# A change to a kernel

A Trainium2 kernel in raw Bass. Each change is traced through the code before it is run; then its result is given, and at the end why.

## The inputs

From the reference program:

~~~python
D_MODEL = 1024
BATCH = 1
SEQ = 256
DEPTH = 1
CHUNK = 64
N_MEM = 256
EPS = 1e-6
ROPE_THETA = 10000.0
RET_HEADS = 4
RET_DK = 64
RET_DV = 128
SWA_HEADS = 4
SWA_KV_HEADS = 2
SWA_DH = 64
SWA_WINDOW = 128
SWA_WIN_CHUNKS = SWA_WINDOW // CHUNK
MEM_HEADS = 4
MEM_DH = 64
N_EXPERTS = 32
TOP_K = 4
D_EXPERT = D_MODEL
SWIGLU_LIMIT = 7.0
SWIGLU_ALPHA = 1.702
MOE_BLOCK = 256
RET_QK_W = RET_HEADS * RET_DK
RET_V_W = RET_HEADS * RET_DV
SWA_Q_W = SWA_HEADS * SWA_DH
SWA_KV_W = SWA_KV_HEADS * SWA_DH
MEM_Q_W = MEM_HEADS * MEM_DH
MEM_KV_W = 2 * MEM_HEADS * MEM_DH
MIX_WIDTH = RET_V_W + SWA_Q_W + MEM_Q_W
IN_SPLITS = (RET_QK_W, RET_QK_W, RET_V_W, RET_V_W, SWA_Q_W, SWA_KV_W, SWA_KV_W, MEM_Q_W)
IN_WIDTH = RET_QK_W * 2 + RET_V_W * 2 + SWA_Q_W + SWA_KV_W * 2 + MEM_Q_W
kernel_name = "hybrid_retention_swa_memory_moe_block"
_drawn_inputs = setup_inputs
def setup_inputs(seed: int = 0) -> dict:
    key = jax.random.key(seed)
    ks = jax.random.split(key, 24)
    f32 = jnp.float32
    nrm = lambda k, shape, s: jax.random.normal(k, shape, f32) * s
    gain = lambda k, shape: 1.0 + 0.02 * jax.random.normal(k, shape, f32)
    x = jax.random.normal(ks[0], (BATCH, SEQ, D_MODEL), f32)
    mem = jax.random.normal(ks[1], (BATCH, N_MEM, D_MODEL), f32)
    offsets = jax.random.randint(ks[2], (BATCH, 1), 0, 64, dtype=jnp.int32) * CHUNK
    positions = (offsets + jnp.arange(SEQ, dtype=jnp.int32)[None, :]).astype(jnp.int32)
    return {
        "x": x,
        "mem": mem,
        "positions": positions,
        "g_mix": gain(ks[3], (DEPTH, D_MODEL)),
        "g_mem": gain(ks[4], (DEPTH, D_MODEL)),
        "w_in": nrm(ks[5], (DEPTH, D_MODEL, IN_WIDTH), D_MODEL ** -0.5),
        "w_mem_kv": nrm(ks[6], (DEPTH, D_MODEL, MEM_KV_W), D_MODEL ** -0.5),
        "swa_q_gain": gain(ks[7], (DEPTH, SWA_DH)),
        "swa_k_gain": gain(ks[8], (DEPTH, SWA_DH)),
        "swa_sinks": nrm(ks[9], (DEPTH, SWA_HEADS), 0.5),
        "mem_q_gain": gain(ks[10], (DEPTH, MEM_DH)),
        "mem_k_gain": gain(ks[11], (DEPTH, MEM_DH)),
        "w_out": nrm(ks[12], (DEPTH, MIX_WIDTH, D_MODEL), MIX_WIDTH ** -0.5),
        "g_ffn": gain(ks[13], (DEPTH, D_MODEL)),
        "w_router": nrm(ks[14], (DEPTH, D_MODEL, N_EXPERTS), D_MODEL ** -0.5),
        "b_router": nrm(ks[15], (DEPTH, N_EXPERTS), 0.01),
        "w_up": nrm(ks[16], (DEPTH, N_EXPERTS, D_MODEL, 2 * D_EXPERT), D_MODEL ** -0.5),
        "b_up": nrm(ks[17], (DEPTH, N_EXPERTS, 2 * D_EXPERT), 0.01),
        "w_down": nrm(ks[18], (DEPTH, N_EXPERTS, D_EXPERT, D_MODEL), D_EXPERT ** -0.5),
        "b_down": nrm(ks[19], (DEPTH, N_EXPERTS, D_MODEL), 0.01),
    }
def setup_inputs(seed=0):
    import zlib
    import numpy as np
    out = dict(_drawn_inputs(seed))
    spreads = {}
    factors = {'g_mem': 7.977,
     'swa_q_gain': 19.191,
     'swa_k_gain': 27.685,
     'swa_sinks': 8.0,
     'mem_q_gain': 6.196,
     'mem_k_gain': 5.577,
     'b_up': 36.727,
     'b_down': 42.49,
     'g_ffn': 4.505,
     'b_router': 7.242}
    for name, (base, spread) in spreads.items():
        noise = np.random.default_rng([zlib.crc32(name.encode()), seed]).standard_normal(out[name].shape)
        drawn = base * np.exp(spread * noise) if base else spread * noise
        out[name] = __import__('jax').numpy.asarray(drawn.astype(out[name].dtype))
    for name, factor in factors.items():
        out[name] = (out[name] * factor).astype(out[name].dtype)
    return out
~~~

## The kernel

This version passes the check below. Parts that the changes do not touch are left out, as marked.

~~~python
from contextlib import ExitStack
import numpy as np
import concourse.bass as bass
from concourse import mybir
P = 128
CHUNK = 64
EPS = 1e-6
ROPE_THETA = 10000.0
RET_HEADS, RET_DV = 4, 128
SWA_HEADS, SWA_KV_HEADS = 4, 2
MEM_HEADS = 4
DH = 64
# ... lines 13 to 20 left out
RING = 12
SLOT_COLS = 4096
# ... lines 23 to 72 left out
def layer_kernel(nc, x, mem, x_turned, mem_turned, positions, w_mq, w_in, w_mem_kv, small_params, w_out_rows, w_router, w_moe, b_up,
                 b_down, constants, out):
    _, S, D = x.shape
    E = w_router.shape[2]
    F = b_up.shape[2] // 2
    TILES = S // P
    KD = D // P
    KF = F // P
    PAIRS = E // 2
    BLOCKS = S // SLOTS
    N = 512
    MQ_BANKS = RV_BANKS = RET_O_BANKS = (2, 7)
    MIXED_BANKS = (0, 1, 3, 4)
    HEAD_BANKS = (5, 6, 0, 1)
# ... lines 87 to 93 stand in the diff
    MIX_CHUNKS = 8
    UP_CHUNKS = KD
    DOWN_CHUNKS = KF // 2
    PAIR_CHUNKS = UP_CHUNKS + DOWN_CHUNKS
# ... lines 98 to 109 stand in the diff
    GAIN_COLS = 3 * KD
    FILLING = 8
    with ExitStack() as ctx:
        def sb(name, shape, dt=F32):
            return ctx.enter_context(nc.sbuf_tensor(name, shape, dt))
        def sem(name):
            return ctx.enter_context(nc.semaphore(name))
        psum = ctx.enter_context(nc.psum_tensor("psum", [P, 8, N], F32))
        everything = sb("everything", [P, RING * SLOT_COLS + 7896])
        count_i = everything[0:1, RING * SLOT_COLS + 7895:].bitcast(I32)
        ring = everything[:, 0:RING * SLOT_COLS].rearrange("p (s c) -> p s c", s=RING)
        at = [RING * SLOT_COLS]
        def carve(cols):
# ... lines 123 to 127 left out
        def taken(slot, *widths):
            at, parts = slot * SLOT_COLS, []
# ... lines 130 to 132 left out
            assert at <= (slot + 1) * SLOT_COLS
# ... lines 134 to 137 left out
        bup_rows = carve(N)
# ... lines 139 to 141 left out
        place = tiles(carve(TILES * (BLOCKS * E + 2)))
# ... lines 143 to 149 left out
        XT_cols, early_half, sig = carve(KD * P), carve(KF * P + D), carve(N)
        actT_cols, Y = early_half[:, 0:KF * P], early_half[:, KF * P:]
        XT, actT = (a.rearrange("p (k s) -> p k s", k=KD) for a in (XT_cols, actT_cols))
        glu, lin = Y[:, 0:N], Y[:, N:2 * N]
# ... lines 154 to 170 left out
        ones, before = borrowed(sel_and_gated[:, TILES * P:], P, P)
# ... lines 172 to 178 left out
        w_group = [everything[:, n * SLOT_COLS:(n + 1) * SLOT_COLS] for n in (1, 2, 3, 9)]
        w_mem = everything[:, 10 * SLOT_COLS:11 * SLOT_COLS]
# ... lines 181 to 186 left out
        hT_and_gains = everything[:, 12 * SLOT_COLS - KD * S:12 * SLOT_COLS + GAIN_COLS]
# ... lines 188 to 204 left out
        slots = [ring[:, s, :] for s in range(RING)]
# ... lines 206 to 243 left out
        two_in = [sem(f"two_in{d}") for d in range(TWOS)]
        early_half_in, second_half_in = sem("early_half_in"), sem("second_half_in")
# ... lines 246 to 249 left out
        half_used = sem("half_used")
        slot_used = sem("slot_used")
# ... lines 252 to 257 left out
        memT_ready, hT_ready = sem("memT_ready"), sem("hT_ready")
        mkv_done, mv_ready, mk_ready = sem("mkv_done"), sem("mv_ready"), sem("mk_ready")
        mq_done, mq_ready = sem("mq_done"), sem("mq_ready")
        swa_done, swa_qk_ready, sv_ready = sem("swa_done"), sem("swa_qk_ready"), sem("sv_ready")
        rqk_done, rqk_ready = sem("rqk_done"), sem("rqk_ready")
        rv_done, rv_ready = sem("rv_done"), sem("rv_ready")
        rg_done, rg_sig, rg_ready = sem("rg_done"), sem("rg_sig"), sem("rg_ready")
        turnedA, turnsA_ready = sem("turnedA"), sem("turnsA_ready")
        turnedB, turnsB_ready = sem("turnedB"), sem("turnsB_ready")
        mem_scored, mem_max_ready, mem_exp, memP_ready = (
            sem("mem_scored"), sem("mem_max_ready"), sem("mem_exp"), sem("memP_ready"))
        swa_scored, swa_max_ready, swa_exp, swaP_ready = (
            sem("swa_scored"), sem("swa_max_ready"), sem("swa_exp"), sem("swaP_ready"))
# ... lines 271 to 277 stand in the diff
        mixed, x2_ready = sem("mixed"), sem("x2_ready")
        h2_turned, h2T_ready, routed, top_ready, top_exp = (
            sem("h2_turned"), sem("h2T_ready"), sem("routed"), sem("top_ready"), sem("top_exp"))
        chosen_ready, gates_ready, placed, count_ready = (
            sem("chosen_ready"), sem("gates_ready"), sem("placed"), sem("count_ready"))
        gates_turned, counted = sem("gates_turned"), sem("counted")
        sel_first = sem("sel_first")
# ... lines 285 to 290 stand in the diff
        up_read = sem("up_read")
        gatesT_ready, bdown_used = sem("gatesT_ready"), sem("bdown_used")
        gated_turned, back_ready = sem("gated_turned"), sem("back_ready")
        act_turned, actT_ready = sem("act_turned"), sem("actT_ready")
        y_half = sem("y_half")
        down_half, y_ready, combined, y_added = sem("down_half"), sem("y_ready"), sem("combined"), sem("y_added")
        def pair_used(q):
            return q * PAIR_CHUNKS + (MIX_CHUNKS + PAIR_CHUNKS)
        def last_half_in(n, i):
            if n == 0:
                return ((two_in[4],), (odd_in[4],), (two_in[5],), (quarters_in[0],))[i]
            return ((tenth_half_in,), (quarters_in[1],), (quarters_in[2],), (quarters_in[3], last_quarter_in))[i]
        block = ctx.enter_context(nc.Block())
        def overflowing(eng):
            eng.wait_ge(count_ready, 1)
# ... lines 306 to 310 left out
        def x_piece(i):
            return slice((KD - FIRST_PIECES[i + 1]) * S, (KD - FIRST_PIECES[i]) * S + (0 if i else GAIN_COLS))
        @block.sync
        def _(sp):
            for i, (k0, k1) in enumerate(zip(FIRST_PIECES, FIRST_PIECES[1:])):
                if i > 0:
                    sp.dma_start(hT_and_gains[:, x_piece(i)], x_turned[:, x_piece(i)]).then_inc(xT_in[i], 16)
                part = slice((KD - k1) * N, (KD - k0) * N)
                sp.dma_start(w_group[3][:, part], w_in[3, :, part]).then_inc(swa_w_in[i], 16)
# ... lines 320 to 324 left out
            sp.dma_start(slots[0][:, 0:2048], w_mq).then_inc(w_mq_in, 16)
# ... lines 326 to 338 left out
            def two_of_pair(p, d):
                return two_chunks(p * (TWOS // 2) + d // 2)[:, d % 2 * 2 * SLOT_COLS:(d % 2 + 1) * 2 * SLOT_COLS]
            def chunk(n):
                return w_moe[n // 4, :, n % 4 * SLOT_COLS:(n % 4 + 1) * SLOT_COLS]
            def first_chunk(j):
                sp.dma_start(slots[j], chunk(j)).then_inc(two_in[j // 2], 16)
            sp.wait_ge(slot_used, 3)
            for n in range(2):
                sp.dma_start(w_out[n], w_out_rows[n]).then_inc(w_out_in[n], 16)
            first_chunk(4)
            sp.wait_ge(squares["mem"], TILES)
            sp.dma_start(slots[0][:, 0:2 * F], chunk(0)[:, 0:2 * F]).then_inc(two_in[0], 16)
            sp.wait_ge(decay_ready, RET_HEADS)
            sp.wait_ge(mk_ready, TILES)
            sp.dma_start(early_half, chunk(0)[:, 2 * F:4 * F]).then_inc(early_half_in, 16)
            sp.dma_start(slots[0][:, 2 * F:4 * F], chunk(PAIR_CHUNKS)[:, 2 * F:4 * F]).then_inc(second_half_in, 16)
# ... lines 355 to 365 stand in the diff
            sp.wait_ge(slot_used, MIX_CHUNKS - 1)
            first_chunk(9)
            for i, (lo, hi) in enumerate(LATE_PIECES):
                if hi < SLOT_COLS // 2 + 1 and i == len(LATE_PIECES) - 1:
                    sp.wait_ge(mixed, 2 * TILES)
                else:
                    sp.wait_ge(half_used, i + 1)
                sp.dma_start(slots[LATE_SLOT][:, lo:hi], chunk(LATE_SLOT)[:, lo:hi]).then_inc(two_in[LATE_SLOT // 2], 16)
            for half in range(2):
                part = slice(half * SLOT_COLS // 2, (half + 1) * SLOT_COLS // 2)
# ... lines 376 to 381 stand in the diff
                for arrived in (odd_in[d],) if d < TWOS - 1 else (tenth_half_in, *quarters_in):
                    sp.sem_inc(arrived, 16)
# ... lines 384 to 409 stand in the diff
                    if d < single:
                        for i, done in enumerate((two_in[d], odd_in[d])):
                            if i >= begun[d]:
                                wait_used(q, 2 * d + i)
                                sp.dma_start(slots[2 * d + i], chunk(q * PAIR_CHUNKS + 2 * d + i)).then_inc(done, 16)
                    else:
                        wait_used(q, 2 * d + 1)
                        sp.dma_start(two_slots[d], two_of_pair(p, d)).then_inc(two_in[d], 16)
                        credit(d)
            def pair_in_thirds(q, p):
                for g in range(TWOS // 2):
                    d = 2 * g
                    wait_used(q, 2 * d + 3)
                    sp.dma_start(four_slots[g], two_chunks(p * (TWOS // 2) + g)).then_inc(two_in[d], 16)
                    sp.sem_inc(two_in[d + 1], 16)
                    credit(d)
                    credit(d + 1)
            def pair_before_last():
                q = PAIRS - 2
                for i, done in enumerate((two_in[0], odd_in[0])):
                    wait_used(q, i)
                    sp.dma_start(slots[i], chunk(q * PAIR_CHUNKS + i)).then_inc(done, 16)
                for d in range(1, TWOS - 2):
                    wait_used(q, 2 * d + 1)
                    sp.dma_start(two_slots[d], two_of_pair(q, d)).then_inc(two_in[d], 16)
                    credit(d)
                for j, done in zip(range(UP_CHUNKS, PAIR_CHUNKS), (two_in[4], odd_in[4], two_in[5], quarters_in[0])):
                    wait_used(q, j)
                    sp.dma_start(slots[j], chunk(q * PAIR_CHUNKS + j)).then_inc(done, 16)
                for arrived in (tenth_half_in, *quarters_in[1:]):
                    sp.sem_inc(arrived, 16)
            def last_pair():
                q = PAIRS - 1
                for j in range(UP_CHUNKS):
                    wait_used(q, j)
                    done = (odd_in if j % 2 else two_in)[j // 2]
                    sp.dma_start(slots[j], chunk(q * PAIR_CHUNKS + j)).then_inc(done, 16)
                for n in range(2):
                    for i in range(DOWN_CHUNKS):
                        j = UP_CHUNKS + i
# ... lines 450 to 452 left out
                        size = SLOT_COLS // 2 // len(arrived)
                        for k, done in enumerate(arrived):
                            first = n * SLOT_COLS // 2 + k * size
                            part = slice(first, first + size)
                            sp.dma_start(slots[j][:, part], chunk(q * PAIR_CHUNKS + j)[:, part]).then_inc(done, 16)
            def store_result():
                for n in range(2):
                    for t in range(TILES):
                        sp.wait_ge(y_added, 2 * n + t + 1)
                        sp.dma_start(out[0, t * P:(t + 1) * P, n * N:(n + 1) * N], xy[:, t, n * N:(n + 1) * N]
# ... lines 463 to 512 left out
        def _(act):
# ... lines 514 to 524 left out
            for k in range(KD):
                nc.scalar.activation(memT[:, k], memT[:, k], ACT.Copy, scale=norm_gain[:, KD + k:KD + k + 1]
# ... lines 527 to 542 left out
            for t in range(TILES):
# ... lines 544 to 546 left out
                nc.scalar.activation(mv[:, t], psum[:, 5 + t, 256:512], ACT.Copy, scale=rs_mem[:, t:t + 1]
                                     ).then_inc(mv_ready, 1)
            for t in range(TILES):
# ... lines 550 to 552 left out
                nc.scalar.activation(sv[:, t], psum[:, t, 384:512], ACT.Copy, scale=rs_x[:, t:t + 1]
                                     ).then_inc(sv_ready, 1)
            def take_rv(t):
                act.wait_ge(rv_done, t + 1)
                nc.scalar.activation(rv[:, t], psum[:, RV_BANKS[t]], ACT.Copy, scale=rs_x[:, t:t + 1]
                                     ).then_inc(rv_ready, 1)
            take_rv(0)
            for n, (dst, b) in enumerate(((mkT, 5), (mqT, 6), (sqT, 0))):
                act.wait_ge(turnedA, n + 1)
                nc.scalar.activation(dst, psum[:, b].rearrange("p (g n) -> p g n", g=2), ACT.Copy
                                     ).then_inc(turnsA_ready, 1)
            act.wait_ge(turnedA, 4)
            nc.scalar.activation(skT, psum[:, 1, 0:256], ACT.Copy).then_inc(turnsA_ready, 1)
# ... lines 566 to 577 left out
            for n, (dst, b) in enumerate(((rqT, 2), (rkT, 7))):
                act.wait_ge(turnedB, n + 1)
                nc.scalar.activation(dst, psum[:, b].rearrange("p (g n) -> p g n", g=2), ACT.Copy
                                     ).then_inc(turnsB_ready, 1)
            for h in range(SWA_HEADS):
                act.wait_ge(swa_max_ready, h + 1)
                for t, (lo, hi) in enumerate(((0, P), (P, 3 * P))):
                    c = 2 * h + t
                    nc.scalar.activation(swaP[:, h, lo:hi], swaP[:, h, lo:hi], ACT.Exp, bias=swa_neg[:, c:c + 1],
                                         accum_out=swa_sum[:, c:c + 1]).then_inc(swa_exp, 1)
                    nc.scalar.activation(swa_sink[:, c:c + 1], parameter("sinks")[:, h:h + 1], ACT.Exp,
                                         bias=swa_neg[:, c:c + 1]).then_inc(swa_exp, 1)
            gate_sigmoid(1)
            for h in range(MEM_HEADS):
                act.wait_ge(memP_turned, h + 1)
# ... lines 593 to 610 stand in the diff
                act.wait_ge(ret_turned, t + 1)
                nc.scalar.activation(catT[:, 0:4, t * P:(t + 1) * P], psum[:, 5 + t].rearrange("p (h n) -> p h n", h=4),
                                     ACT.Copy).then_inc(cat_ret, 1)
            def square_half(c):
                n, t = c // 2, c % 2
                if n == 1:
                    act.wait_ge(squares["ffn"], t + 1)
                parts = ((0, N // 2, x2_half, 1), (N // 2, N, x2_ready, 4)) if c == 3 else ((0, N, x2_ready, c + 1),)
                for i, (lo, hi, ready, value) in enumerate(parts):
                    act.wait_ge(ready, value)
                    spare = XT_cols[:, t * N + lo:t * N + hi]
                    nc.scalar.activation(spare, xy[:, t, n * N + lo:n * N + hi], ACT.Square, scale=D ** -0.5,
                                         accum_out=ss_half[:, c + i:c + i + 1]).then_inc(squares["ffn"], 1)
            square_half(0)
            square_half(1)
            for t in range(TILES):
                square_half(2 + t)
                act.wait_ge(top_ready, t + 1)
# ... lines 629 to 634 stand in the diff
            def pair(q, bdown=False):
                for i in range(2):
                    act.wait_ge(glu_ready, 2 * q + (i + 1))
                    nc.scalar.activation(sig, glu, ACT.Sigmoid, scale=ALPHA).then_inc(sig_ready, 1)
                    if i == 0:
                        act.wait_ge(gated_turned, q + 1)
                        nc.scalar.activation(back, psum[:, BACK_BANK, 0:256].rearrange("p (t n) -> p t n", t=TILES), ACT.Copy
                                             ).then_inc(back_ready, 1)
                    elif bdown:
                        act.wait_ge(act_ready, 2 * q + 2)
                        act.dma_start(Y[0:E, :], b_down[0]).then_inc(expert_biases_in, 16)
                    act.wait_ge(act_turned, 2 * q + (i + 1))
                    nc.scalar.activation(actT[:, 4 * i:4 * i + 4],
                                         psum[:, TURN_BANKS[i]].rearrange("p (k s) -> p k s", k=4), ACT.Copy
                                         ).then_inc(actT_ready, 1)
                for n in range(2):
# ... lines 651 to 654 left out
                    else:
                        act.wait_ge(slot_used, pair_used(q))
                    parts = ((0, N // 2, y_half), (N // 2, N, y_ready)) if n == 1 else ((0, N, y_ready),)
                    for lo, hi, ready in parts:
                        nc.scalar.activation(Y[:, n * N + lo:n * N + hi], psum[:, DOWN_BANKS[n], lo:hi], ACT.Copy
# ... lines 660 to 669 left out
        def _(dve):
# ... lines 671 to 679 left out
            for i, k in enumerate(reversed(range(KD))):
# ... lines 681 to 692 left out
            for part in (TWO_PI_HI, TWO_PI_MID, TWO_PI_LO):
                step(V.scalar_tensor_tensor(out=angle[:, 0:2], in0=turns[:], scalar=-part, in1=angle[:, 0:2],
# ... lines 695 to 796 left out
            for h in range(SWA_HEADS):
# ... lines 798 to 801 left out
                for t, (lo, hi) in enumerate(((0, P), (P, 3 * P))):
                    V.tensor_scalar(swaP[:, h, lo:hi], swaP[:, h, lo:hi], swa_inv[:, 2 * h + t:2 * h + t + 1], None,
                                    ALU.mult).then_inc(swaP_ready, 1)
            for t in range(TILES):
                head_sums("ret", tmpA[:, t * N:(t + 1) * N], ss_ret[:, 4 * t:4 * t + 4], t + 1, 4)
            for t in range(TILES):
                dve.wait_ge(rstd["ret"], t + 1)
                o = tmpB[:, t * N:(t + 1) * N]
# ... lines 810 to 812 left out
            def add_mixed(c):
                n, t = c // 2, c % 2
                dve.wait_ge(mixed, c + 1)
                parts = ((0, N, x2_ready),) if c < 3 else ((0, N // 2, x2_half), (N // 2, N, x2_ready))
                for lo, hi, ready in parts:
                    part = xy[:, t, n * N + lo:n * N + hi]
                    V.tensor_tensor(part, psum[:, MIXED_BANKS[c], lo:hi], part, ALU.add).then_inc(ready, 1)
# ... lines 820 to 832 left out
            def choose(t):
                dve.wait_ge(routed, t + 1)
# ... lines 835 to 840 left out
                V.tensor_scalar(chosen[:, t], spared[:, t], -GONE, None, ALU.is_equal).then_inc(chosen_ready, 1)
# ... lines 842 to 873 left out
            V.memset(place[:, :, BLOCKS * E:], -FAR)
            choose(1)
            place_and_select(1)
            def build_sel(q):
                for t in range(TILES):
                    for e in range(2):
                        last = V.tensor_scalar(sel[:, t, e * SLOTS:(e + 1) * SLOTS], constant("iota"),
                                               place[:, t, bass.ds(2 * q + e, 1)], rs_ffn[:, t:t + 1],
                                               ALU.is_equal, ALU.mult)
                last.then_inc(sel_ready, 1)
            def build_gated(q, p):
                for t in range(TILES):
                    for e in range(2):
                        last = V.tensor_scalar(gated[:, t, e * SLOTS:(e + 1) * SLOTS], constant("iota"),
                                               place[:, t, bass.ds(2 * q + e, 1)], gates[:, t, bass.ds(2 * p + e, 1)],
                                               ALU.is_equal, ALU.mult)
                last.then_inc(gated_ready, 1)
            def take_gathered(q, i, banks=GATHER_BANKS):
                dve.wait_ge(gathered, 2 * q + (i + 1))
                turned_gain(XT[:, 4 * i:4 * i + 4], psum[:, banks[i]], 2 * KD, 4 * i, 4, P).then_inc(xt_ready, 1)
            for b in range(BLOCKS):
                last = V.tensor_scalar(place[:, :, b * E:(b + 1) * E], spots, -1.0 - b * SLOTS, None, ALU.add)
# ... lines 896 to 898 left out
            turned_gain(XT[:, 0:2], psum[:, FIRST_GATHER_BANKS[0], 0:2 * P], 2 * KD, 0, 2, P).then_inc(xt_first, 1)
            dve.wait_ge(gathered, 1)
            turned_gain(XT[:, 2:4], psum[:, FIRST_GATHER_BANKS[1], 2 * P:4 * P], 2 * KD, 2, 2, P).then_inc(xt_ready, 1)
            dve.wait_ge(counted, 1)
            step(V.tensor_reduce(count_f, psum[:, 4, 256:256 + E], AX_X, ALU.max))
            V.tensor_copy(count_i, count_f[0:1]).then_inc(count_ready, 1)
            take_gathered(0, 1, FIRST_GATHER_BANKS[2:])
            def pair(q, p, first=False):
                if not first:
# ... lines 908 to 910 left out
                if not first:
# ... lines 912 to 928 left out
            def add_result(done):
                for c in range(4):
                    n, t = c // 2, c % 2
                    dve.wait_ge(combined, done - 3 + c)
                    part = xy[:, t, n * N:(n + 1) * N]
                    V.tensor_tensor(part, psum[:, RESULT_BANKS[c]], part, ALU.add).then_inc(y_added, 1)
            pair(0, 0, first=True)
# ... lines 936 to 943 left out
        def _(pe):
# ... lines 945 to 950 left out
            for i, k in enumerate(reversed(range(KD))):
# ... lines 952 to 973 left out
            def project(n, t, b, done, steps=range(KD), used=0):
                pe.wait_ge(w_group_in[n], 16)
                for k in steps:
                    mm = pe.matmul(psum[:, b], hT[:, k, t * P:(t + 1) * P], w_group_sb[n][:, k],
                                   start=k == 0, stop=k == KD - 1)
                    if used and k == steps[0]:
                        mm.then_inc(slot_used, used)
# ... lines 981 to 1030 left out
            def score_ret(g):
                for b in range(2):
                    for h in (2 * g, 2 * g + 1):
# ... lines 1034 to 1040 left out
                        elif h == 0:
                            mm.then_inc(slot_used, 1)
            pe.wait_ge(turnsB_ready, 2)
            pe.wait_ge(rg_ready, 1)
            score_ret(0)
            for h in range(MEM_HEADS):
                pe.wait_ge(memP_ready, 2 * h + 2)
                pe.wait_ge(swa_max_ready, h + 1)
                for b in range(2):
                    for t in range(TILES):
                        c = b * 256 + t * P
                        mm = turn(psum[:, HEAD_BANKS[h], c:c + P], memP[:, h, t, b * P:(b + 1) * P])
                mm.then_inc(memP_turned, 1)
            score_ret(1)
            for g in range(2):
                pe.wait_ge(retP_ready, 2 * g + 2)
                for h in (2 * g, 2 * g + 1):
# ... lines 1058 to 1070 stand in the diff
                    for r in range(2):
# ... lines 1072 to 1078 stand in the diff
                for c in range(3):
                    mm = turn(psum[:, HEAD_BANKS[h], c * P:(c + 1) * P], swaP[:, h, c * P:(c + 1) * P])
                mm.then_inc(swaP_turned, 1)
            for g in range(2):
                pe.wait_ge(swaPT_ready, 2 * g + 2)
                for c, (t, b) in enumerate(((0, 0), (1, 0), (1, 1))):
                    for r in range(2):
                        h = 2 * g + r
# ... lines 1087 to 1093 stand in the diff
                    k = (6, 7, 4, 5, 0, 1, 2, 3)[i]
                    if i == 4 and n == 0:
                        pe.wait_ge(cat_ret, t + 1)
                    mm = pe.matmul(psum[:, MIXED_BANKS[c]], catT[:, k, t * P:(t + 1) * P],
                                   w_out_sb[n][:, k], start=i == 0, stop=i == KD - 1)
                    if c == 3 and i in (3, 5):
                        mm.then_inc(half_used, 1)
                if i == KD - 1:
                    mm.then_inc(mixed, 1)
            def turn_h2(c):
                i, t = c // 2, c % 2
                if c == 3:
                    pe.wait_ge(x2_half, 1)
                else:
                    pe.wait_ge(x2_ready, c + 1)
                for k in range(4):
                    first = (4 * i + k) * P
# ... lines 1111 to 1113 left out
                    mm = turn(psum[:, bank, col * P:(col + 1) * P], xy[:, t, first:first + P])
                    if k == 0 and c in (1, 3):
                        mm.then_inc(slot_used, 1)
                    elif c == 3 and k == 1:
                        mm.then_inc(h2_half, 1)
                mm.then_inc(h2_turned, 1)
            def route(t, steps=range(KD)):
                for k in steps:
                    if t == 1 and k == 4:
                        pe.wait_ge(h2T_half, 1)
                    elif k % 4 == 0 or (t == 1 and k == 6):
# ... lines 1125 to 1127 left out
                if k == KD - 1:
                    mm.then_inc(routed, 1)
            def count(t):
# ... lines 1131 to 1133 left out
                pe.wait_ge(chosen_ready, t + 1)
# ... lines 1135 to 1139 left out
            for t in range(TILES):
                pe.wait_ge(ret_gated, t + 1)
                for h in range(RET_HEADS):
                    c = t * N + h * P
# ... lines 1144 to 1164 left out
            def bias(p, banks, start=False):
                for n in banks:
                    rows = slice(n * E, (n + 1) * E)
                    mm = pe.matmul(psum[:, n], whose[rows, :], bup_rows[rows, :], start=start, stop=False,
                                   skip_group_check=True)
                return mm
            def gather(q, ks=range(KD), banks=GATHER_BANKS):
# ... lines 1172 to 1179 left out
            def gather_first(t, ks, done=None):
                pe.wait_ge((sel_first, sel_ready)[t], 1)
                for k in ks:
                    c = (k % 4) * P
                    mm = pe.matmul(psum[:, FIRST_GATHER_BANKS[k // 2], c:c + P], xy[:, t, k * P:(k + 1) * P], sel[:, t],
# ... lines 1185 to 1198 left out
            def turn_gates():
                pe.wait_ge(count_ready, 1)
# ... lines 1201 to 1204 left out
            def combine(q, cs=range(4), start=False):
                pe.wait_ge(back_ready, q + 1)
                for c in cs:
                    n, t = c // 2, c % 2
                    pe.wait_ge(y_ready, 2 * q + (n + 1))
                    pe.matmul(psum[:, RESULT_BANKS[c]], back[:, t], Y[:, n * N:(n + 1) * N], start=start, stop=False,
                              skip_group_check=True).then_inc(combined, 1)
            def combine_bdown(cs):
                pe.wait_ge(gatesT_ready, 1)
                pe.wait_ge(expert_biases_in, 16 * 5)
                for c in cs:
                    n, t = c // 2, c % 2
                    mm = pe.matmul(psum[:, RESULT_BANKS[c]], gatesT[0:E, t], Y[0:E, n * N:(n + 1) * N], start=False, stop=False,
                                   skip_group_check=True)
                if c == 3:
                    mm.then_inc(bdown_used, 1)
            def turn_act(q, i):
                pe.wait_ge(act_ready, 2 * q + (i + 1))
                for k in range(4):
                    mm = turn(psum[:, TURN_BANKS[i], k * P:(k + 1) * P], sig[:, k * P:(k + 1) * P])
                mm.then_inc(act_turned, 1)
            def wait_chunk(q, j, first, second=False):
                if first:
                    if j % 2 == 0:
                        pe.wait_ge(two_in[j // 2], 16 * (len(LATE_PIECES) + 2) if j == LATE_SLOT else 32)
                elif j % 2 == 0:
                    pieces = 0 if j or second else len(THIRD_PIECES) - 2
                    pe.wait_ge(two_in[j // 2], q * 16 + 16 * (TWO_LOADS[j // 2] - 1 + pieces))
                elif j < PAIR_CHUNKS - 1:
                    pe.wait_ge(odd_in[j // 2], q * 16)
            def last_down(q):
                for n in range(2):
                    for i in range(DOWN_CHUNKS):
                        if n == 0 and i == 1:
                            turn_act(q, 1)
                        if n == 0 and i % 2 == 0:
                            pe.wait_ge(actT_ready, 2 * q + (i // 2 + 1))
                        if (n, i) == (1, 1):
                            combine(q, (0, 1))
                        arrived = last_half_in(n, i)
                        if n == 0 and i % 2 == 0:
                            pe.wait_ge(arrived[0], q * 16 + 16 * (TWO_LOADS[UP_CHUNKS // 2 + i // 2] - 1))
                        else:
                            pe.wait_ge(arrived[0], q * 16)
                        for k in range(2):
                            if k == 1 and len(arrived) == 2:
                                pe.wait_ge(last_quarter_in, 16)
                            for e in range(2):
                                r = e * SLOTS
                                column = ((2 * n + k) * 2 + e) * N
                                mm = pe.matmul(psum[r:r + SLOTS, DOWN_BANKS[n]], actT[:, 2 * i + k, r:r + SLOTS],
                                               slots[UP_CHUNKS + i][:, column:column + N],
                                               start=i == 0 and k == 0, stop=i == DOWN_CHUNKS - 1 and k == 1)
                                if n + i + k + e == 0:
                                    mm.then_inc(slot_used, 1)
                        if n == 1:
                            mm.then_inc(slot_used, 1)
                        elif i == DOWN_CHUNKS - 1:
                            mm.then_inc(down_half, 1)
            def pair(q, p, first=False, second=False, bdown=False, next_too=False, last_one=False, own=False):
                half = UP_CHUNKS // 2
                order = FIRST_ORDER[:UP_CHUNKS] if first else range(UP_CHUNKS)
                if not first:
                    at_once = not second and not last_one
# ... lines 1269 to 1279 left out
                for place, j in enumerate(order):
                    if j == 2 and (second or last_one):
                        if second:
                            gather(q, range(KD // 2, KD))
                        combine(q - 1, (2, 3) if second else range(4), start=second)
                        pe.wait_ge(xt_ready, 2 * q + 2)
                        bias(p, (1, 3), start=True).then_inc(biased, 1)
                    if first and j == 0:
                        pe.wait_ge(xt_first, 1)
                    elif first and j == 1:
                        pe.wait_ge(xt_ready, 1)
                    elif first and j == 2:
                        pe.wait_ge(xt_ready, 2)
                    if j == UP_CHUNKS - 1:
                        if first:
                            bias(p, (1, 3)).then_inc(biased, 1)
                        pe.wait_ge(gated_ready, q + 1)
                        pe.wait_ge(up_read, 2 * q + 1)
                        turn(psum[:, BACK_BANK, 0:P], gated[:, 0])
                        turn(psum[:, BACK_BANK, P:2 * P], gated[:, 1]).then_inc(gated_turned, 1)
                        turn_act(q, 0)
                    wait_chunk(q, j, first, second)
                    weights = [slots[j][:, k * 2 * F:(k + 1) * 2 * F] for k in range(2)]
                    last = j % half == half - 1
                    for i in range(1 if first and j == 0 else 2):
                        k = 2 * (j % half) + i
                        if second and j == 0 and i == 1:
                            pe.wait_ge(second_half_in, 16)
                        for part in range(2):
                            bank = j // half + 2 * part
# ... lines 1310 to 1328 stand in the diff
                            count_all()
                        elif first and i == 0 and j == 2:
                            turn_gates()
                    if not last:
                        mm.then_inc(slot_used, 1)
                    if first and j == half - 2:
                        pe.wait_ge(early_half_in, 16)
                        for part in range(2):
                            for e in range(2):
                                r = e * SLOTS
                                column = (2 * part + e) * N
                                pe.matmul(psum[r:r + SLOTS, 2 * part], XT[:, 1, r:r + SLOTS],
                                          early_half[:, column:column + N], start=False, stop=False,
                                          skip_group_check=True)
                pe.wait_ge(back_ready, q + 1)
                if last_one:
                    last_down(q)
                    return
                for i in range(DOWN_CHUNKS):
                    if i == 1:
                        turn_act(q, 1)
                    if i % 2 == 0:
                        pe.wait_ge(actT_ready, 2 * q + (i // 2 + 1))
                    if next_too and i == 1:
                        pe.wait_ge(up_read, 2 * q + 2)
                        gather(q + 1, range(KD // 2))
                    elif next_too and i == 2:
                        gather(q + 1, range(KD // 2, KD))
# ... lines 1357 to 1362 stand in the diff
                        for k in range(2):
                            if last and (n, k) == (1, 1) and not next_too:
                                combine(q, (0, 1), start=first)
                            if last and not first:
                                pe.wait_ge(quarters_in[2 * n + k], q * 16)
# ... lines 1368 to 1375 stand in the diff
                            if last and k == 1 and n == 0:
                                mm.then_inc(down_half, 1)
                    mm.then_inc(slot_used, 1)
                    if bdown and i == DOWN_CHUNKS - 2:
                        combine_bdown(range(4))
                if own:
                    combine(q, (2, 3))
            pair(0, 0, first=True)
            pair(1, 1, second=True)
            overflow = overflowing(pe)
            with pe.Fori(2, BDOWN_PAIR) as q:
                pair(q, q)
# ... lines 1388 to 1393 left out
            pe.matmul(psum[:, RESULT_BANKS[2], 0:N // 2], back[:, 0], Y[:, N:N + N // 2], start=False, stop=False,
                      skip_group_check=True)
            pe.wait_ge(y_ready, 2 * PAIRS)
            pe.matmul(psum[:, RESULT_BANKS[2], N // 2:N], back[:, 0], Y[:, N + N // 2:2 * N], start=False, stop=False,
# ... lines 1398 to 1445 left out
~~~

## The check

Each version is built for the chip and then run in the instruction-level simulator with its race detector on. The run must end, and the outputs must be finite and agree with the reference within bounds. A version can fail by a data race, a semaphore race, a deadlock, NaN or inf, wrong values, a read of memory that it has not written, or a refusal by the build. The simulator fills memory that was never written with NaN and refuses most reads of bytes that still belong to an earlier tile. The race detector takes semaphore waits and drains, with what follows from them, as order. Queue order serves between TensorE's matmuls and transposes, except in the row-tile case below; on another engine it does not order a compute instruction's write after an earlier compute instruction's read, whatever the distance. It also counts as data races, when nothing orders them, two engines on one PSUM bank and 32-partition quadrant, reads included; two matmuls from different row tiles of one tiling mode into one bank and quadrant; and two Pool instructions in which different Q7 cores both read or both write the same 16 partitions, the cores being counted from each operand's start partition. A wait on an engine's compute instruction covers its earlier compute instructions. Most reads of SBUF or PSUM bytes last written under another tensor's name are refused, padding included.

## Change 1, to the kernel above

~~~diff
--- before.py
+++ after.py
@@ -87,7 +87,7 @@
     RET_BANKS = (2, 7, 3, 4)
     H2_BANKS, H2_LAST = (2, 7, 5, 6), 3
     ROUTE_BANKS, COUNT_BANKS = (2, 5), (2, 4)
-    FIRST_GATHER_BANKS, GATHER_BANKS = (6, 3, 7, 7), (3, 1)
+    FIRST_GATHER_BANKS, GATHER_BANKS = (1, 3, 4, 4), (3, 1)
     DOWN_BANKS, TURN_BANKS, BACK_BANK = (0, 2), (0, 1), 2
     RESULT_BANKS = (4, 5, 6, 7)
     assert (S, D, F, E) == (256, 1024, 1024, P // 4) and mem.shape[1] == S
@@ -98,12 +98,13 @@
     TWOS = PAIR_CHUNKS // 2
     assert RING == PAIR_CHUNKS
     FIRST_ORDER = (0, 1, 4, 5, 2, 3, 6, 7, 8, 9, 10, 11)
-    SECOND_PIECES = {0: (0, 1, 2), **{j: (0, 2, 4) for j in range(1, 6)}}
-    THIRD_PIECES = (0, 1, 2, 4)
+    SECOND_PIECES = {0: (3, 4), **{j: (0, 4, 8) for j in range(1, 6)}, 9: (3, 8)}
+    THIRD_PIECES = (0, 3, 4, 8)
     LATE_SLOT = 10
+    MOVED, MOVED_SLOT, MOVED_BANKS = 3 * 512, 9, (6, 7, 5)
     LATE_PIECES = ((2048, 4096), (0, 1024), (1024, 2048))
     TWO_LOADS = [int(sum(1 + (len(LATE_PIECES) - 1 if j == LATE_SLOT else j == LATE_SLOT + 1) + (len(SECOND_PIECES[j]) - 1 if j in SECOND_PIECES else 1)
-                         for j in (2 * d, 2 * d + 1))) for d in range(TWOS)]
+                         for j in (2 * d, 2 * d + 1))) + (d == MOVED_SLOT // 2) for d in range(TWOS)]
     BDOWN_PAIR = 8
     WIDE = (4, 12)
     FIRST_PIECES = (0, 1, 2, 4, KD)
@@ -271,7 +272,8 @@
         ret_scored, retP_ready = sem("ret_scored"), sem("retP_ready")
         memP_turned, memPT_ready = sem("memP_turned"), sem("memPT_ready")
         swaP_turned, swaPT_ready = sem("swaP_turned"), sem("swaPT_ready")
-        mem_read, swa_read, ret_read = sem("mem_read"), sem("swa_read"), sem("ret_read")
+        heads_read = sem("heads_read")
+        RET_READ, MEM_READ, SWA_READ = TILES, TILES + 1, TILES + 2
         cat_mem, cat_swa, ret_gated, ret_turned, cat_ret = (
             sem("cat_mem"), sem("cat_swa"), sem("ret_gated"), sem("ret_turned"), sem("cat_ret"))
         x2_half, h2_half, h2T_half, xt_first = sem("x2_half"), sem("h2_half"), sem("h2T_half"), sem("xt_first")
@@ -285,6 +287,7 @@
         sel_ready, gated_ready, whose_ready = sem("sel_ready"), sem("gated_ready"), sem("whose_ready")
         biased, gathered, xt_ready = sem("biased"), sem("gathered"), sem("xt_ready")
         gathered_two = sem("gathered_two")
+        moved = sem("moved")
         glu_ready, lin1_ready = sem("glu_ready"), sem("lin1_ready")
         sig_ready, act_ready = sem("sig_ready"), sem("act_ready")
         up_done = sem("up_done")
@@ -355,11 +358,11 @@
             for j in range(1, 4):
                 sp.wait_ge(slot_used, 3 + j)
                 first_chunk(j)
-            sp.wait_ge(ret_read, TILES)
+            sp.wait_ge(heads_read, RET_READ)
             first_chunk(6)
-            sp.wait_ge(mem_read, 1)
+            sp.wait_ge(heads_read, MEM_READ)
             first_chunk(5)
-            sp.wait_ge(swa_read, 1)
+            sp.wait_ge(heads_read, SWA_READ)
             first_chunk(7)
             sp.wait_ge(ret_turned, TILES)
             first_chunk(8)
@@ -376,6 +379,8 @@
                 if half == 1:
                     sp.wait_ge(routed, TILES)
                 sp.dma_start(slots[11][:, part], chunk(11)[:, part]).then_inc(two_in[5], 16)
+            sp.wait_ge(moved, len(MOVED_BANKS))
+            sp.dma_start(slots[MOVED_SLOT][:, 0:MOVED], chunk(PAIR_CHUNKS)[:, 0:MOVED]).then_inc(two_in[0], 16)
             def wait_used(q, j):
                 sp.wait_ge(slot_used, q * PAIR_CHUNKS + (MIX_CHUNKS - PAIR_CHUNKS + j + 1))
             def credit(d):
@@ -384,26 +389,25 @@
             def second_pair():
                 halves = len(LATE_PIECES) - 1
                 for place, j in enumerate(FIRST_ORDER):
-                    pieces = SECOND_PIECES.get(j, (0, 4))
+                    pieces = SECOND_PIECES.get(j, (0, 8))
                     for c0, c1 in zip(pieces, pieces[1:]):
-                        if c1 == pieces[-1] == 2:
+                        if c1 == pieces[-1]:
                             wait_used(1, place)
-                        elif c1 < 4:
+                        else:
                             halves += 1
                             sp.wait_ge(half_used, halves)
-                        else:
-                            wait_used(1, place)
-                        part = slice(c0 * SLOT_COLS // 4, c1 * SLOT_COLS // 4)
+                        part = slice(c0 * SLOT_COLS // 8, c1 * SLOT_COLS // 8)
                         sp.dma_start(slots[j][:, part], chunk(PAIR_CHUNKS + j)[:, part]).then_inc(two_in[j // 2], 16)
                 for d in range(TWOS):
                     credit(d)
                 for c0, c1 in zip(THIRD_PIECES, THIRD_PIECES[1:]):
-                    if c1 < 4:
-                        halves += 1
-                        sp.wait_ge(half_used, halves)
-                    else:
+                    if c0 == 3:
+                        sp.wait_ge(half_used, halves + 1)
+                        sp.dma_start(slots[MOVED_SLOT][:, 0:MOVED], chunk(PAIR_CHUNKS + MOVED_SLOT)[:, 0:MOVED]
+                                     ).then_inc(two_in[MOVED_SLOT // 2], 16)
+                    elif c0 == 4:
                         wait_used(2, 0)
-                    part = slice(c0 * SLOT_COLS // 4, c1 * SLOT_COLS // 4)
+                    part = slice(c0 * SLOT_COLS // 8, c1 * SLOT_COLS // 8)
                     sp.dma_start(slots[0][:, part], chunk(2 * PAIR_CHUNKS)[:, part]).then_inc(two_in[0], 16)
             def pair(q, p, single=0, begun=(0, 0, 0)):
                 for d in range(TWOS):
@@ -593,18 +597,18 @@
                 nc.scalar.activation(memPT[:, h], psum[:, HEAD_BANKS[h]].rearrange("p (b n) -> p b n", b=2), ACT.Copy
                                      ).then_inc(memPT_ready, 1)
             for t in range(TILES):
-                act.wait_ge(ret_read, t + 1)
+                act.wait_ge(heads_read, t + 1)
                 nc.scalar.activation(tmpA[:, t * N:(t + 1) * N], psum[:, RET_O_BANKS[t]], ACT.Square
                                      ).then_inc(squares["ret"], 1)
             for h in range(SWA_HEADS):
                 act.wait_ge(swaP_turned, h + 1)
                 nc.scalar.activation(swaPT[:, h], psum[:, HEAD_BANKS[h], 0:3 * P], ACT.Copy).then_inc(swaPT_ready, 1)
-            act.wait_ge(mem_read, 1)
+            act.wait_ge(heads_read, MEM_READ)
             nc.scalar.activation(catT[:, 6:8], psum[:, 3].rearrange("p (g n) -> p g n", g=2), ACT.Copy
                                  ).then_inc(cat_mem, 1)
             for n in range(4):
                 act.dma_start(bup_rows[n * E:(n + 1) * E, :], b_up[0, :, n * N:(n + 1) * N]).then_inc(expert_biases_in, 16)
-            act.wait_ge(swa_read, 1)
+            act.wait_ge(heads_read, SWA_READ)
             nc.scalar.activation(catT[:, 4:6], psum[:, 4].rearrange("p (g n) -> p g n", g=2), ACT.Copy
                                  ).then_inc(cat_swa, 1)
             for t in range(TILES):
@@ -629,6 +633,15 @@
                 nc.scalar.activation(powers[:, t], logits[:, t], ACT.Exp, bias=top_neg[:, t:t + 1])
                 nc.scalar.activation(top_g[:, t], top_v[:, t, 0:TOP_K], ACT.Exp, bias=top_neg[:, t:t + 1],
                                      accum_out=top_sum[:, t:t + 1]).then_inc(top_exp, 1)
+            act.wait_ge(two_in[MOVED_SLOT // 2], 32)
+            act.wait_ge(routed, TILES)
+            act.wait_ge(chosen_ready, TILES)
+            for i, b in enumerate(MOVED_BANKS):
+                nc.scalar.activation(psum[:, b], slots[MOVED_SLOT][:, i * N:(i + 1) * N], ACT.Copy).then_inc(moved, 1)
+            act.wait_ge(moved, len(MOVED_BANKS))
+            act.wait_ge(slot_used, MIX_CHUNKS + 1)
+            for i, b in enumerate(MOVED_BANKS):
+                nc.scalar.activation(slots[0][:, i * N:(i + 1) * N], psum[:, b], ACT.Copy).then_inc(moved, 1)
             act.wait_ge(gates_turned, 1)
             nc.scalar.activation(gatesT[0:E], psum[0:E, 4, 0:256].rearrange("p (t n) -> p t n", t=TILES), ACT.Copy
                                  ).then_inc(gatesT_ready, 1)
@@ -1058,13 +1071,13 @@
                     mm = pe.matmul(psum[:, RET_O_BANKS[0], h * P:(h + 1) * P], retP[:, h, 0:P], rv[:, 0, h * P:(h + 1) * P],
                                    start=True, stop=True)
                 if g == 1:
-                    mm.then_inc(ret_read, 1)
+                    mm.then_inc(heads_read, 1)
                 for h in (2 * g, 2 * g + 1):
                     pe.matmul(psum[:, RET_O_BANKS[1], h * P:(h + 1) * P], retP[:, h, P:2 * P], rv[:, 0, h * P:(h + 1) * P],
                               start=True, stop=False)
                     mm = pe.matmul(psum[:, RET_O_BANKS[1], h * P:(h + 1) * P], retP[:, h, 2 * P:3 * P],
                                    rv[:, 1, h * P:(h + 1) * P], start=False, stop=True)
-            mm.then_inc(ret_read, 1)
+            mm.then_inc(heads_read, 1)
             for g in range(2):
                 pe.wait_ge(memPT_ready, 2 * g + 2)
                 for b in range(2):
@@ -1072,7 +1085,7 @@
                         h = 2 * g + r
                         mm = pe.matmul(psum[r * DH:(r + 1) * DH, 3, g * 256:(g + 1) * 256], mv[:, b, h * DH:(h + 1) * DH],
                                        memPT[:, h, b], start=b == 0, stop=b == 1)
-            mm.then_inc(mem_read, 1)
+            mm.then_inc(heads_read, 1)
             for h in range(SWA_HEADS):
                 pe.wait_ge(swaP_ready, 2 * h + 2)
                 pe.wait_ge(memPT_ready, h + 1)
@@ -1087,7 +1100,7 @@
                         first = g * 256 + t * P
                         mm = pe.matmul(psum[r * DH:(r + 1) * DH, 4, first:first + P], sv[:, b, g * DH:(g + 1) * DH],
                                        swaPT[:, h, c * P:(c + 1) * P], start=b == 0, stop=b == t)
-            mm.then_inc(swa_read, 1)
+            mm.then_inc(heads_read, 1)
             def mix(c, steps):
                 n, t = c // 2, c % 2
                 for i in steps:
@@ -1310,19 +1323,21 @@
                             for e in range(2):
                                 r = e * SLOTS
                                 column = (2 * part + e) * N
+                                rows = weights[i]
+                                if second and j + i == 0 and column < MOVED:
+                                    rows = slots[MOVED_SLOT]
                                 mm = pe.matmul(psum[r:r + SLOTS, bank], XT[:, k, r:r + SLOTS],
-                                               weights[i][:, column:column + N],
+                                               rows[:, column:column + N],
                                                start=first and k == 0 and j >= half,
                                                stop=k == KD - 1, skip_group_check=True)
                                 if place > 0 and order[place - 1] == half - 1 and i + part + e == 0:
                                     mm.then_inc(slot_used, 1)
-                            if (first or second) and j == 0 and i + part == 0:
-                                mm.then_inc(half_used, 1)
                             if last and i == 1:
                                 mm.then_inc(up_done, 1)
-                        if i == 0 and (first and j in SECOND_PIECES and j > 0 or second and j == 0):
+                        if i == 0 and (first and 0 < j < 6 or second and j == 0):
                             mm.then_inc(half_used, 1)
                         if first and i == 0 and j == half + 1:
+                            pe.wait_ge(count_ready, 1)
                             gather_first(0, range(KD // 2, KD))
                             gather_first(1, range(KD // 2, KD), gathered)
                         elif first and i == 0 and j == 1:
@@ -1357,6 +1372,8 @@
                     last = i == DOWN_CHUNKS - 1
                     slot = slots[UP_CHUNKS + i]
                     wait_chunk(q, UP_CHUNKS + i, first)
+                    if first and UP_CHUNKS + i == MOVED_SLOT:
+                        pe.wait_ge(moved, 2 * len(MOVED_BANKS))
                     for n in range(2):
                         if not first and i == DOWN_CHUNKS - 2 and n == 1:
                             pe.wait_ge(tenth_half_in, q * 16)
@@ -1368,8 +1385,9 @@
                             for e in range(2):
                                 r = e * SLOTS
                                 column = ((2 * n + k) * 2 + e) * N
+                                rows = slots[0] if first and UP_CHUNKS + i == MOVED_SLOT and column < MOVED else slot
                                 mm = pe.matmul(psum[r:r + SLOTS, DOWN_BANKS[n]], actT[:, 2 * i + k, r:r + SLOTS],
-                                               slot[:, column:column + N],
+                                               rows[:, column:column + N],
                                                start=i == 0 and k == 0, stop=last and k == 1)
                                 if i + k + n + e == 0:
                                     mm.then_inc(slot_used, 1)
~~~

### Trace

**Step 1, the hunks in order.**
- `FIRST_GATHER_BANKS` goes from (6, 3, 7, 7) to (1, 3, 4, 4).
- `SECOND_PIECES` and `THIRD_PIECES` are now in eighths of a slot. `MOVED` = 1536 columns, `MOVED_SLOT` = 9, `MOVED_BANKS` = (6, 7, 5). `TWO_LOADS` gains one for d == 4.
- `ret_read`, `mem_read` and `swa_read` become `heads_read`, with values 2, 3 and 4. Semaphore `moved` is new.
- SP: after `moved` reaches 3, pair 1's chunk 0, columns 0:1536, goes into slots[9] and increments `two_in[0]`.
- SP `second_pair`: one piece 1536:2048 for slot 0, one piece 1536:4096 for slot 9, and the third-pair pieces with slot 9's missing part on `two_in[4]`.
- ACT: waits on `heads_read`; copies slots[9] to PSUM banks 6, 7, 5, then from there to slots[0].
- PE: `heads_read` increments; pair 1's chunk 0 rows come from slots[9]; fewer `half_used`; a `count_ready` wait before the late gather; pair 0's chunk 9 rows come from slots[0] after `moved` reaches 6.

**Step 2, `heads_read`.** All four increments are on PE matmuls in program order: RET_O tile 0, tile 1, mem, swa. Values 1, 2, 3 and 4 are reached in that order, because matmuls complete in program order by the Trainium skill's TensorE page. ACT waits for 1, 2, 3, 4; SP waits for 2, 3, 4. The merge keeps each meaning.

**Step 3, gather banks.** Bank 1 last held mixed c = 1, read by DVE before it builds the selection that `sel_first` announces. Up matmuls reach banks 1 and 3 at j = 4, behind `pe.wait_ge(xt_ready, 1)` at j = 1, which covers DVE's reads of both. Bank 4 holds the counts at 256:288; the late gather at j = 5 overwrites 0:512, behind `pe.wait_ge(count_ready, 1)`. DVE signals that after reading the counts. It needs `gathered` 1 and `counted` 1; `count_all` stands at place 1, earlier than place 3. `turn_gates` at j = 2 rewrites bank 4 behind `pe.wait_ge(xt_ready, 2)`, so DVE has read the gather. The start flags of `gather_first` are left out, but the pattern of shared banks is unchanged.

**Step 4, ACT's copies.** Bank 5 held tile 1's routing. `routed` at 2 and `chosen_ready` at 2 put PE's write and DVE's read before the copy. Banks 6 and 7 held turned h2, which routing consumed. Operands are fp32 [128, 512], one bank each, legal for ScalarE in both directions. The copy back into slots[0] waits for `slot_used` 9, which is MIX_CHUNKS + 1: pair 0's j = 0 matmuls. The first block's own reads in the second round follow `moved` 3. Could this deadlock? PE reaches 9 after `xt_first` and the loads, none of which needs a later ACT instruction in the printed lines. `combine` writes banks 5, 6, 7 only after `moved` 6. These close.

**Step 5, slots[9] in PSUM transit.** ACT waits `two_in[4]` for 32: chunks 8 and 9, 16 each. Later increments of that semaphore sit behind pair 0's down chunks, which PE enters after `back_ready`, later on ACT. That wait is exact. PE reads the moved rows after `moved` 6, and SP refills slots[0] columns 0:1536 only after the `wait_used(1, place)` sequence. Those reads are covered as well.

**Step 6, the new DMA on `two_in[0]`.** The lines are:
`sp.wait_ge(moved, len(MOVED_BANKS))`
`sp.dma_start(slots[MOVED_SLOT][:, 0:MOVED], ...).then_inc(two_in[0], 16)`.
Printed increments before it are chunk 0's first half and `first_chunk(1)`: 16 + 16 = 32. PE waits for them with `pe.wait_ge(two_in[j // 2], ... 32)` at pair 0, j = 0. Is the moved DMA kept behind that wait? Its issue needs `moved` 3, which needs `two_in[4]` at 32, `routed` 2 and `chosen_ready` 2. PE's `routed` comes from routing, before `pair(0, 0, first=True)`. SP's other waits, on `half_used`, `mixed` and `routed`, also come from PE work before pair 0. None has `two_in[0]` behind it.

Three increments of 16 can therefore come before a wait for 32. By the DMA page of the Trainium skill, completion is not FIFO per issuing engine, and two DMAs sharing one semaphore can pass a wait before the earlier has landed. The moved DMA plus chunk 0 can meet 32 with chunk 1 outstanding. In the old code the first extra increment of `two_in[0]` sat behind `half_used` from PE's own j = 0 matmul, after the wait; that increment is removed by the diff.

**Step 7, the totals of `two_in[0]`.** `TWO_LOADS[0]` for j = 0: 1 + 0 + (len((3, 4)) − 1) = 2. For j = 1: 1 + 0 + 2 = 3. Total 5, and d == 4 is false. Actual loads through pair 1: chunk 0, chunk 1, the moved part, piece 1536:2048, and two pieces of chunk 1, making 6 or 96. The old code had 3 + 3 = 6 on both sides. Pair 1's wait at j = 0 is 16 + 16 × (5 − 1) = 80, one load short. Chunk 1 of pair 1 is otherwise guarded only by `odd_in[0]`, which SP credits without waiting for data.

The third-pair piece c0 = 0 is also issued with no `half_used` wait, so it can arrive before PE's pair 1 wait: up to seven increments against 80. For pair 2 the wait is 32 + 16 × (4 + 2) = 128, against 144 needed with three third pieces. The shortfall persists through the loop.

**Step 8, `two_in[4]`.** Chunks 8 and 9, their pair 1 reloads and the moved part make 5, and `TWO_LOADS[4]` = 1 + 1 + 1 + 1 + 1 = 5. The extra load for slot 9 waits for `half_used` at `halves + 1`. But pair 1's j = 8 wait is 16 + 64 = 80, and that extra load is one of the five. PE signals this `half_used` at j = 0 of pair 1, before j = 8. This count balances.

**Step 9, `half_used` counts.** Pair 0 gives one each for j = 1 to 5. `second_pair` takes one each for j = 1, 4, 5, 2, 3, also five. Pair 1's j = 0 gives the next one, matching `halves + 1`.

**Step 10, weighing.** The earliest fault is at pair 0's first weight wait: 32 on `two_in[0]` can be met by different sets of three unordered DMA completions. This holds on the order structure, whatever the timing. The short count in pair 1 is met next and would also leave slots[1] read beside its DMA. A semaphore race is the likely first report, with a data race on the slot the alternative.

Verdict before the run: it fails with a semaphore race (chance of passing: 4 in 100).

### Result

The version failed with a semaphore race.

~~~text
SemaphoreRace: PE (I-2106) waits for semaphore $126 two_in0 >= 80, which can be met by SP (I-113) (incremented it to 48), SP (I-115) (incremented it to 64), SP (I-117) (incremented it to 80) and also by SP (I-117) (incremented it to 80), SP (I-119) (incremented it to 96), SP (I-158) (incremented it to 112): on hardware the wait may pass after either.
~~~

## Trying a fix

Step 7 found it: `two_in0 >= 80` is pair 1's wait. I-113 to I-119 (48 to 96) are the moved rows, slot 0's piece and chunk 1's two pieces. I-158 (112) is the unguarded third piece. The moved rows need another semaphore, the third piece a wait.

~~~diff
--- before.py
+++ after.py
@@ -381,5 +381,5 @@
                 sp.dma_start(slots[11][:, part], chunk(11)[:, part]).then_inc(two_in[5], 16)
             sp.wait_ge(moved, len(MOVED_BANKS))
-            sp.dma_start(slots[MOVED_SLOT][:, 0:MOVED], chunk(PAIR_CHUNKS)[:, 0:MOVED]).then_inc(two_in[0], 16)
+            sp.dma_start(slots[MOVED_SLOT][:, 0:MOVED], chunk(PAIR_CHUNKS)[:, 0:MOVED]).then_inc(second_half_in, 16)
             def wait_used(q, j):
                 sp.wait_ge(slot_used, q * PAIR_CHUNKS + (MIX_CHUNKS - PAIR_CHUNKS + j + 1))
@@ -401,7 +401,7 @@
                 for d in range(TWOS):
                     credit(d)
+                sp.wait_ge(half_used, halves + 1)
                 for c0, c1 in zip(THIRD_PIECES, THIRD_PIECES[1:]):
                     if c0 == 3:
-                        sp.wait_ge(half_used, halves + 1)
                         sp.dma_start(slots[MOVED_SLOT][:, 0:MOVED], chunk(PAIR_CHUNKS + MOVED_SLOT)[:, 0:MOVED]
                                      ).then_inc(two_in[MOVED_SLOT // 2], 16)
@@ -1317,6 +1317,6 @@
                     for i in range(1 if first and j == 0 else 2):
                         k = 2 * (j % half) + i
-                        if second and j == 0 and i == 1:
-                            pe.wait_ge(second_half_in, 16)
+                        if second and j == 0 and i == 0:
+                            pe.wait_ge(second_half_in, 32)
                         for part in range(2):
                             bank = j // half + 2 * part
~~~

`two_in[0]` now has five loads through pair 1, exactly the 80 awaited, and pair 2's 128 adds three third pieces, all issued after that wait. `second_half_in` has just two loads, both counted by 32, and the moved rows no longer touch pair 0's wait for 32. `half_used` 8 needs nothing from the third pieces, so no deadlock appears. The risk is a second fault in later pairs or a left-out user of `second_half_in`. Chance of passing: 83 in 100.

The patched version passed the check.

The run confirms that the three hunks together cure the fault; no hunk was tested alone, and a chip was not tried. "The moved rows need another semaphore" is too strong: raising `TWO_LOADS[0]` to 6 would also count them at pair 1's wait. The patch gives up the third pair's early 0:1536 load, and PE awaits the second half one matmul group sooner. That `second_half_in` has "just two loads" was a guess about left-out lines.

## Why change 1 failed

The deciding rule is that an increment left out of a wait's count must be ordered after the wait or after the increments it counted. The message shows it, and the Trainium skill's DMA page agrees that completions on a shared semaphore are not FIFO. Before the change, `TWO_LOADS[0]` was 6 and every third piece waited on PE's progress. A chip could read an unlanded weight piece (not run).

The trace in hindsight. Step 7 decided it: 80 against 96, and seven increments up to 112. Its pair 2 count, 128 against 144, also holds: the c0 = 3 branch falls through to the slot 0 load. The patched version restores both counts by taking the moved DMA off `two_in[0]`, and puts the third pieces behind `half_used`.

Step 10 ranked the faults wrongly: "The earliest fault is at pair 0's first weight wait". The message names the wait for 80, which comes later in PE's order, so the true fault was the one ranked next.

Step 6's claim that the moved DMA and chunk 0 "can meet 32 with chunk 1 outstanding", which step 10 repeats as holding "whatever the timing", is not borne out by the report. The patched version does not test it, since there the moved DMA no longer counts on that semaphore. Printed lines order that DMA after the loads that the wait counts: ACT raises `moved` only after `two_in[4]` reaches 32, and chunks 8 and 9 are later DMAs on SP's queue, whose increments land after those of chunk 0's first half and chunk 1 on the same 16 SDMA engines. The claim was therefore wrong, and pair 0's wait for 32 is sound. Step 3 rested on left-out start flags.

To carry over. When a change splits or moves a DMA that counts on a shared semaphore, recount every load before each wait by running the issuing loop, and check that each later load on that semaphore is ordered after the wait, or after the increments that the wait counted.
